# A change to a kernel

A Trainium2 kernel in raw Bass. Each change is traced through the code before it is run; then its result is given, and at the end why.

## The inputs

From the reference program:

~~~python
D_MODEL = 2048
BATCH = 1
SEQ = 256
DEPTH = 1
CHUNK = 64
HG_HEADS = 8
HG_DK = 128
HG_DV = 128
HG_WIDTH = HG_HEADS * HG_DV
AT_HEADS = 16
AT_DH = 64
AT_WIDTH = AT_HEADS * AT_DH
LEFT_CHUNKS = 8
BAND = (LEFT_CHUNKS + 1) * CHUNK
REL_CLIP = 256
N_REL = 2 * REL_CLIP + 1
D_FF = 4 * D_MODEL
N_BRANCH = 2
EPS = 1e-6
D_IN = 4 * HG_WIDTH + 3 * AT_WIDTH + N_BRANCH * D_MODEL
SPLIT_POINTS = (HG_WIDTH, 2 * HG_WIDTH, 3 * HG_WIDTH, 4 * HG_WIDTH,
                4 * HG_WIDTH + AT_WIDTH, 4 * HG_WIDTH + 2 * AT_WIDTH, 4 * HG_WIDTH + 3 * AT_WIDTH)
GRID_W = 64
GM_GROUPS = 8
GM_HEAD = 128
GM_WIDTH = GM_GROUPS * GM_HEAD
CHUNK_2 = 128
NA_HEADS = 16
NA_HEAD_DIM = 64
NA_WIDTH = NA_HEADS * NA_HEAD_DIM
NA_KR = 8
NA_KC = 16
IN_COLS = 2 * GM_WIDTH + 3 * NA_WIDTH + N_BRANCH * D_MODEL
D_FF_2 = 5504
CONV_W = 3
RMS_EPS = 1e-6
LN_EPS = 1e-5
NEG_INF = -1e30
_drawn_inputs = setup_inputs
def setup_inputs(seed=0):
    out = dict(first_inputs(seed))
    for name, value in second_inputs(seed + 1).items():
        if name != "x":
            out[name + "_2"] = value
    return out
def setup_inputs(seed=0):
    import zlib
    import numpy as np
    out = dict(_drawn_inputs(seed))
    spreads = {}
    factors = {'hg_norm_w': 6.794,
     'rel_bias': 5.947,
     'norm_mix_w': 4.459,
     'gm_ln_b_2': 8.0,
     'conv_b_2': 8.0,
     'norm_mlp_w': 8.0}
    for name, (base, spread) in spreads.items():
        noise = np.random.default_rng([zlib.crc32(name.encode()), seed]).standard_normal(out[name].shape)
        drawn = base * np.exp(spread * noise) if base else spread * noise
        out[name] = __import__('jax').numpy.asarray(drawn.astype(out[name].dtype))
    for name, factor in factors.items():
        out[name] = (out[name] * factor).astype(out[name].dtype)
    return out
~~~

## The kernel

This version passes the check below. Parts that the changes do not touch are left out, as marked.

~~~python
from contextlib import ExitStack
import concourse.bass as bass
import numpy as np
from concourse import mybir
F32 = mybir.dt.float32
F32R = mybir.dt.float32r
BF16 = mybir.dt.bfloat16
ALU = mybir.AluOpType
ACT = mybir.ActivationFunctionType
AX_X = mybir.AxisListType.X
ds = bass.ds
P = 128
T = 256
NT = T // P
D = 2048
KD = D // P
HEADS = 8
WIDTH = HEADS * P
FF1 = 4 * D // P
FF2 = 5504 // P
N_REL = 513
RPB_R, RPB_C = 15, 31
# ... lines 23 to 27 left out
NREL_COLS = 384
RPB_BACK = RPB_R * RPB_C - 1 - (10 * RPB_C + 63 + 15)
SLOTS = 5
LEAD = 4
RAW = 4
KB = 8
CHUNK = 512
OUT_ACT = 3 * D // 8
BLOCK = KB * P
class Phase:
    def __init__(self, name, before, iters, blocks, tiles, crosses, shapes=None):
        self.name, self.iters, self.blocks, self.tiles, self.crosses = name, iters, blocks, tiles, crosses
# ... lines 40 to 48 left out
    def block(self, i, b):
        return self.base + self.blocks * i + b
    def tile(self, i, t):
        return self.tbase + self.tiles * i + t
    def cross(self, i, c):
        return self.cbase + self.crosses * i + c
    def slot(self, i, b):
        return self.block(i, b) % SLOTS
    def landed(self, i, b):
        return (self.block(i, b) // SLOTS + 1) * 16
    def size(self, b):
        kt, cols = self.shapes.get(b, (KB, P))
        return kt * cols
    def source(self, i, b):
        return self.start + self.words * i + P * sum(self.size(c) for c in range(b))
class Step:
    def __init__(self, kind, group, t, value=0, half=0):
        self.kind, self.group, self.t, self.value, self.half = kind, group, t, value, half
# ... lines 67 to 79 stand in the diff
        "ffn1last": downs(FF1 // KB - 1),
        "ffn2first": [s for t in range(FF2 % KB) for s in up_steps(-1, t, 2)] + mixed_steps(0, 2, tail),
        "ffn2": mixed_steps(1, 2, downs(0)) + mixed_steps(2, 2, downs(1), 2),
        "ffn2last": downs(FF2 // KB - 1),
    }
# ... lines 85 to 101 stand in the diff
    for name, iters, blocks, tiles, crosses, shapes in plan:
        before = out[name] = Phase(name, before, iters, blocks, tiles, crosses, shapes)
    return out
# ... lines 105 to 114 left out
):
    ph = phases()
    last_phase = ph["ffn2last"]
    with ExitStack() as ctx:
        def sb(name, shape, dt=F32):
            return ctx.enter_context(nc.sbuf_tensor(name, shape, dt))
        def psum(name):
            return ctx.enter_context(nc.psum_tensor(name, [P, 512], F32))
        def sem(name):
            return ctx.enter_context(nc.semaphore(name))
        w_raw = [sb(f"w_raw{s}", [P, BLOCK]) for s in range(SLOTS)]
        w_hi = [sb(f"w_hi{s}", [P, BLOCK], F32R) for s in range(SLOTS)]
        w_lo = [sb(f"w_lo{s}", [P, BLOCK], F32R) for s in range(SLOTS)]
        hT = sb("hT", [P, KD, T])
        XU = sb("XU", [P, KD, 2 * T], F32R)
        XY = sb("XY", [P, KD, 2 * T], F32R)
        G = sb("G", [P, 2 * KD, T])
        Gf = G[:, :, :].rearrange("p a t -> p (a t)")
        U = G[:, 0:KD, :]
        squares = G[:, KD:2 * KD, :]
        sums = sb("sums", [P, 9, P], F32R)
        masks = sb("masks", [P, 9, P], BF16)
        ident = sb("ident", [P, P])
        ones = sb("ones", [P, P])
        cols = sb("cols", [P, P])
        convc = sb("convc", [P, 4, 2 * FF2])
        small = sb("small", [P, 64])
# ... lines 142 to 146 left out
        sqacc = sb("sqacc", [P, 2, T])
        sqb = sb("sqb", [P, 2, T])
        lg_hi = sb("lg_hi", [P, NT, P], F32R)
        lg_lo = sb("lg_lo", [P, NT, P], F32R)
        AT = sb("AT", [P, 3, P])
# ... lines 152 to 154 left out
        probs = sb("probs", [P, NT, 2, T])
        pT = sb("pT", [P, 4, P])
        bias = sb("bias", [P, 2, NREL_COLS])
        soft = sb("soft", [P, 4, 2, 2])
        acc = [psum("acc0"), psum("acc1")]
        acc_first = psum("acc_first")
        psE, psA, psT, psS, psX = (psum(n) for n in ("psE", "psA", "psT", "psS", "psX"))
        C_MIX1, C_MLP1, C_FIN1, C_MIX2, C_FFN2, C_FIN2, C_LB, C_LNG, C_LNB = 0, 16, 32, 48, 64, 80, 96, 112, 120
        eps_rms, eps_ln, hgw = small[:, 0:1], small[:, 1:2], small[:, 2:3]
# ... lines 164 to 166 left out
        tok_r1, tok_ln, tok_ms, tok_rs = (small[:, 40 + 2 * n:42 + 2 * n] for n in range(4))
        val_sum, val_mean, val_sq, val_rs = small[:, 48:52], small[:, 52:54], small[:, 54:56], small[:, 56:58]
        val_banks = [[acc[0], acc[1]], [psA, psE]]
        gain, shift = Gf[:, 0:WIDTH], Gf[:, WIDTH:2 * WIDTH]
# ... lines 171 to 178 left out
        def head2_bank(i, t):
            return acc[(7 * i + t) % 2]
        def values(a):
            return Gf[:, 24 * T + a * WIDTH:24 * T + (a + 1) * WIDTH]
# ... lines 183 to 191 stand in the diff
            j, half = divmod(b, 2)
            return i * 16 + (4 * (j // 2) + 2 * half + j % 2)
        def mixed_before(b, blocks):
            return [b // 2 - 1] if b and b % 2 == 0 else [b // 2] if b == blocks - 1 else []
# ... lines 196 to 199 left out
        def ring_half(group, n):
            return group % 2 * KB + n
        landed = [sem(f"landed{s}") for s in range(SLOTS)]
        hi_done, lo_ready, w_used = sem("hi_done"), sem("lo_ready"), sem("w_used")
        acc_free, cross_ready = sem("acc_free"), sem("cross_ready")
# ... lines 205 to 211 left out
        stat_done, rs_ready = sem("stat_done"), sem("rs_ready")
        names = {}
        def S(name):
            if name not in names:
                names[name] = sem(name)
            return names[name]
        TILE_CREDIT = 2
        block = ctx.enter_context(nc.Block())
        @block.sync
        def _(sp):
# ... lines 222 to 230 left out
            def load_x(q):
                sp.dma_start(hT[:, 2 * q:2 * q + 2, :], x_t[:, 2 * q:2 * q + 2, :]).then_inc(x_in[q], 16)
            def side(name, i, b):
                if name == "heads1" and b == 4:
                    offset = i * (2 * N_REL) + 1
                    sp.wait_ge(S("scores_read1"), i * 2)
                    sp.dma_start(bias[:, :, :], bass.AP(tensor=rel_bias.tensor, offset=offset,
                                                        ap=[[1, P], [N_REL, 2], [1, NREL_COLS]])).then_inc(S("bias1_in"), 16)
                if name == "ffn1last" and b == 0:
                    sp.dma_start(HS[:, 0:2, :, :].rearrange("p a b c -> p (a b c)"), w_s_t).then_inc(S("ws_in"), 16)
                    sp.dma_start(HS[:, 2:4, :, :].rearrange("p a b c -> p (a b c)"),
                                 bass.AP(tensor=mix_bias.tensor, offset=0, ap=[[0, P], [1, WIDTH]])).then_inc(S("bs_in"), 16)
                    sp.dma_start(kTop[:, 0:64], window).then_inc(S("bs_in"), 16)
# ... lines 244 to 249 stand in the diff
                    for r in range(2):
                        for h in range(2):
                            sp.dma_start(
                                bias[64 * r:64 * r + 64, h, :].rearrange("p (j k) -> p j k", k=64),
                                bass.AP(tensor=rpb_back.tensor,
                                        offset=offset + (h * RPB_R * RPB_C + r * RPB_C),
                                        ap=[[1, 64], [RPB_C, 6], [1, 64]])).then_inc(S("bias2_in"), 16)
            load_x(0)
            for name, p in ph.items():
                for i in range(p.iters):
                    for b in range(p.blocks):
                        load(name, p, i, b)
                        side(name, i, b)
                        if name == "vals1" and b < 5:
# ... lines 264 to 282 stand in the diff
                                            start=first and k == 0, stop=last and k == nk - 1 and k % 2 == 1,
                                            skip_group_check=True)
# ... lines 285 to 291 stand in the diff
                        high(k)
                        done = low(k)
# ... lines 294 to 301 stand in the diff
                hi = w_hi[s][:, :].rearrange("p (k n) -> p k n", k=2)
                lo = w_lo[s][:, :].rearrange("p (k n) -> p k n", k=2)
                pe.wait_ge(lo_ready, p.block(0, b) - RAW + 1)
                for k in range(2):
                    pe.wait_ge(*ready(k0 + k))
                    for a in range(NT):
                        bank, first, last = banks[a], k0 + k == 0, k0 + k == KD - 1
                        x_hi, x_lo = (X[:, k0 + k, T * n + a * P:T * n + (a + 1) * P] for n in range(2))
                        nc.tensor.matmul(bank[:, :], x_hi, hi[:, k, :], start=first, stop=False, skip_group_check=True)
                        nc.tensor.matmul(bank[:, :], x_hi, lo[:, k, :], start=False, stop=False, skip_group_check=True)
                        done = nc.tensor.matmul(bank[:, :], x_lo, hi[:, k, :], start=False, stop=last, skip_group_check=True)
                done.then_inc(w_used, 1)
# ... lines 314 to 327 left out
            def one_by_one(s, base):
                return lambda k: (s, base + k + 1)
# ... lines 330 to 462 left out
            def branches(name):
                p = ph[name]
                X = XY if name == "branch1" else XU
                x = name[-1]
                for i in range(p.iters):
                    for b in range(p.blocks):
# ... lines 469 to 478 stand in the diff
                for i in range(p.iters):
                    for b in range(p.blocks):
                        if b % 2 == 0:
                            bank_free(p, i, b // 2)
                        products(p, i, b, acc[b // 2 % 2], X, KB * (b % 2), b % 2 == 0, b % 2 == 1,
                                 operand=one_by_one(S(f"m_ready{name[-1]}"), 0) if b < 2 else None)
# ... lines 485 to 499 stand in the diff
                            rms_sum()
                        tile += s.half
                        continue
                    nk = FF2 % KB if s.group < 0 else KB
# ... lines 504 to 516 stand in the diff
            ffn("ffn1last", 0, XY, XU, S("act1_ready"))
            p = ph["gmv"]
            pe.wait_ge(acc_free, ph["ffn1last"].tile(0, KD - 3) + 1 + TILE_CREDIT)
            for b in range(p.blocks):
                c = b // (KD // 2)
                if b in (KD, 3 * KD // 2):
                    pe.wait_ge(S("gv_ready"), NT * (c - 1))
# ... lines 524 to 532 left out
            def mix(i):
# ... lines 534 to 537 left out
                for n in range(2 * NT):
                    h, a = i + n // NT, n % NT
                    done = nc.tensor.matmul(psA[:, n * P:(n + 1) * P], values(a)[:, h * P:(h + 1) * P],
                                            HS[:, 0:2, :, :].rearrange("p a b c -> p (a b c)")[:, ds(h * P, P)],
                                            start=True, stop=True)
                done.then_inc(S("mix_full"), 1)
# ... lines 544 to 549 left out
            }
            p = ph["heads2"]
            for i in range(p.iters):
# ... lines 553 to 576 stand in the diff
            act.dma_start(cols[:, :], columns).then_inc(v_in, 16)
            act.dma_start(ident[:, :], identity).then_inc(c_in, 16)
            act.preload_act_table_set("natural_log_exp_and_others")
            def round_block(p, i, b):
# ... lines 581 to 585 left out
                if p.block(i, c) >= RAW + SLOTS:
                    act.wait_ge(w_used, p.block(i, c) - SLOTS + 1)
                act.activation(w_hi[s][:, 0:n], w_raw[s][:, 0:n], ACT.Copy).then_inc(hi_done, 1)
            def copy_cross(p, i, c, b, bank):
                act.wait_ge(w_used, p.block(i, b) + 1)
                act.activation(cross[:, p.cross(i, c) % 2, :], bank[:, T:2 * T], ACT.Copy).then_inc(cross_ready, 1)
# ... lines 592 to 669 left out
            def high_of_attention(x, i, X):
                act.wait_ge(S(f"attended{x}"), i + 1)
                act.activation(X[:, ds(i + HEADS, 1), 0:T], psS[:, 0:T].rearrange("p (a t) -> p a t", a=1),
                               ACT.Copy).then_inc(S(f"ybh_ready{x}"), 1)
            for i in range(p.iters):
                for b in range(p.blocks):
# ... lines 676 to 696 left out
                    if b in (6, 8, 10, 12):
# ... lines 698 to 702 left out
                        act.activation(HS[:, 0, :, :], psE[:, :], ACT.Exp).then_inc(S("decay_exp"), 1)
# ... lines 704 to 708 left out
                    if b == 14:
                        act.wait_ge(S("top_full"), i + 1)
                        act.activation(AT[:, 1, :], psE[:, T:T + P], ACT.Copy).then_inc(S("top_copied"), 1)
                        round_next(p, i, b)
                    if b == 16:
                        act.wait_ge(S("o_full"), i + 1)
                        act.activation(wk(0), psE[:, 0:T], ACT.Copy).then_inc(S("o_copied"), 1)
# ... lines 716 to 728 stand in the diff
                p, x = ph[name], name[-1]
                act.wait_ge(S(f"gates_z{x}"), HEADS)
                for i in range(p.iters):
# ... lines 732 to 757 left out
            act.wait_ge(stat_done, 2)
            rstd(rs[:, :], psS[:, 0:T], D, eps_rms, rs1[:, :], rs_ready)
            def next_operand(p, j):
# ... lines 761 to 763 left out
                act.activation(sqb[:, 1, :], hT[:, j, :], ACT.Square,
                               scale=cols[:, C_FIN1 + j:C_FIN1 + j + 1]).then_inc(sq2_ready, 1)
            def ffn1(name, i):
                p, tile, c = ph[name], 0, 0
                for b, s in enumerate(FFN[name]):
# ... lines 769 to 775 stand in the diff
                        c += 1
                    if name == "ffn1last" and b:
                        next_operand(p, b - 1)
                    tile += s.half if s.kind == "up" else 1
# ... lines 780 to 784 left out
            def norms_one():
                act.wait_ge(stat_done, 3)
                link(act.activation(rs[:, :], psS[:, 0:T], ACT.Ln, bias=eps_rms, scale=1.0 / D))
                act.activation(rs1[:, :], rs[:, :], ACT.Exp, scale=-0.5).then_inc(S("rs1_ready"), 1)
# ... lines 789 to 835 left out
            for i in range(p.iters):
                for b in range(p.blocks):
# ... lines 838 to 844 left out
                    if b == 6:
                        act.wait_ge(S("ya_z2"), i + 1)
                        act.activation(XU[:, ds(i, 1), 0:T], work[:, 1:2, 0:T], ACT.Copy).then_inc(S("yah_ready2"), 1)
# ... lines 848 to 855 left out
                    if b == 13:
                        high_of_attention(2, i, XU)
            branches("branch2", XY)
# ... lines 859 to 873 stand in the diff
                if u.value == 0:
                    act.wait_ge(S("gate_conv"), n + 1)
                    act.activation(wk(4), wk(2), ACT.Silu).then_inc(S("gate_silu"), 1)
                else:
                    act.wait_ge(S("act2_z"), n + 1)
                    act.activation(XY[:, ring_half(u.group, u.t), 0:T], wk(5), ACT.Copy).then_inc(S("act2_hi"), 1)
            def ffn2(name, i, late):
                p, tile, c = ph[name], 0, 0
                for b, s in enumerate(FFN[name]):
                    round_block(p, i, b)
                    conv_late(*late)
                    late = (None, 0)
                    if b and complete(FFN[name][b - 1]):
# ... lines 887 to 889 left out
                        ch = n + u.value * FF2
                        act.activation(wk(2 + u.value), work[:, u.value, 0:T], ACT.Identity, scale=convc[:, 0, ds(ch, 1)],
                                       bias=convc[:, 3, ds(ch, 1)]).then_inc(S("conv_first"), 1)
# ... lines 893 to 915 stand in the diff
                act.wait_ge(S("out_scaled1"), c + 1)
                act.dma_start(out[0, P:2 * P, c * OUT_ACT:(c + 1) * OUT_ACT], part).then_inc(S("out_done"), 16)
        @block.gpsimd
        def _(pool):
            def add_square(n):
                pool.wait_ge(sq_ready, n + 1)
                nc.gpsimd.tensor_tensor(sqacc[:, 0, :], sqacc[:, 0, :], sqb[:, 0, :], ALU.add).then_inc(sq_added, 1)
                pool.wait_ge(sq_added, n + 1)
            def clear_sums():
                nc.gpsimd.memset(sqacc[:, :, :], 0.0).then_inc(S("sums_cleared"), 1)
                cleared[0] += 1
                pool.wait_ge(S("sums_cleared"), cleared[0])
            cleared = [0]
            nc.gpsimd.memset(ones[:, :], 1.0).then_inc(S("ones_set"), 1)
# ... lines 930 to 948 left out
            pool.wait_ge(stat_done, 1)
            clear_sums()
            out_projection("out1", 0)
            pool.wait_ge(stat_done, 2)
            clear_sums()
            p = ph["ffn1last"]
            for b in range(p.blocks):
                add_square(KD + b)
                pool.wait_ge(sq2_ready, b + 1)
                nc.gpsimd.tensor_tensor(sqacc[:, 1, :], sqacc[:, 1, :], sqb[:, 1, :], ALU.add).then_inc(sq2_added, 1)
                pool.wait_ge(sq2_added, b + 1)
# ... lines 960 to 972 stand in the diff
            V = nc.vector
            def mark(ins, s, value):
                ins.then_inc(s, 1)
                dve.wait_ge(s, value)
            def low_part(p, i, b):
# ... lines 978 to 981 left out
                dve.wait_ge(hi_done, p.block(i, c) - RAW + 1)
                V.tensor_tensor(w_lo[s][:, 0:n], w_raw[s][:, 0:n], w_hi[s][:, 0:n].bitcast(F32),
                                ALU.subtract).then_inc(lo_ready, 1)
            def tile_sum(p, i, c, b, t, bank, dst):
                dve.wait_ge(cross_ready, p.cross(i, c) + 1)
                mark(V.tensor_tensor(dst, bank[:, 0:T], cross[:, p.cross(i, c) % 2, :], ALU.add), acc_free,
                     p.tile(i, t) + 1 + TILE_CREDIT)
# ... lines 989 to 1047 left out
            def low_of_attention(x, i, X):
                dve.wait_ge(S(f"ybh_ready{x}"), i + 1)
                mark(V.tensor_tensor(X[:, ds(i + HEADS, 1), T:2 * T], psS[:, 0:T].rearrange("p (a t) -> p a t", a=1),
                                     X[:, ds(i + HEADS, 1), 0:T].bitcast(F32), ALU.subtract), S(f"yb_ready{x}"), i + 1)
# ... lines 1052 to 1063 left out
            for i in range(p.iters):
                for b in range(p.blocks):
# ... lines 1066 to 1104 left out
                    if b in (8, 10, 12, 14):
# ... lines 1106 to 1113 left out
                        if h:
                            ins = V.tensor_tensor(AT[:, 2 * a, :], AT[:, 2 * a, :], wk(8)[:, 0:P], ALU.add)
# ... lines 1116 to 1128 left out
                    if b in (11, 13, 15, 17):
                        n = (b - 11) // 2
                        tile_sum(p, i, 5 + n, b, 5 + n, bank, wk(8))
                        ins = V.tensor_tensor(G[:, ds(i * 4 + n, 1), :], work[:, 8:9, 0:T],
# ... lines 1133 to 1137 left out
                    if b == 12:
                        softmax_back(0, P, 1, i)
                    if b == 16:
# ... lines 1141 to 1153 stand in the diff
                    for b in range(p.blocks):
                        low_part(p, i, b)
                        j, half = divmod(b, 2)
# ... lines 1157 to 1169 left out
            def add_to_residual(p, i, b, t, bank, j):
                dve.wait_ge(w_used, p.block(i, b) + 1)
                h = hT[:, ds(j, 1), :]
                link(V.tensor_tensor(h, bank[:, 0:T].rearrange("p (a t) -> p a t", a=1), h, ALU.add))
                mark(V.tensor_tensor(h, bank[:, T:2 * T].rearrange("p (a t) -> p a t", a=1), h, ALU.add), acc_free,
                     p.tile(i, t) + 1 + TILE_CREDIT)
# ... lines 1176 to 1190 left out
            out_projection("out1", XY, 0, C_MLP1)
            dve.wait_ge(rs_ready, 2)
            def ffn1(name, i):
# ... lines 1194 to 1200 stand in the diff
                        n, at = made(name, i, s.group) + s.t, ring_half(s.group, s.t)
                        mark(V.scalar_tensor_tensor(wk(1), wk(0), 0.0, wk(0), ALU.max, ALU.mult), S("act1_z"), n + 1)
                        dve.wait_ge(S("act1_hi"), n + 1)
# ... lines 1204 to 1210 left out
                    tile += s.half if s.kind == "up" else 1
# ... lines 1212 to 1257 left out
            for i in range(p.iters):
                for b in range(p.blocks):
# ... lines 1260 to 1286 left out
                    if b in (7, 9, 11, 13):
                        n = (b - 7) // 2
                        tile_sum(p, i, 3 + n, b, 3 + n, bank, wk(8))
                        ins = V.tensor_tensor(G[:, ds(i * 4 + n, 1), :], work[:, 8:9, 0:T],
# ... lines 1291 to 1312 left out
            def ffn2(name, i, late):
                p, tile, c = ph[name], 0, 0
                for b, s in enumerate(FFN[name]):
                    low_part(p, i, b)
                    if late is not None:
                        low_product(*late)
                        late = None
                    if b and complete(FFN[name][b - 1]):
# ... lines 1321 to 1326 left out
                        ins = V.scalar_tensor_tensor(y, work[:, u.value, 2:T + 2], convc[:, 2, ds(ch, 1)], y, ALU.mult, ALU.add)
                        if u.value == 0:
                            mark(ins, S("gate_conv"), n + 1)
                        else:
                            link(ins)
                            dve.wait_ge(S("gate_silu"), n + 1)
                            mark(V.tensor_tensor(wk(5), wk(4), y, ALU.mult), S("act2_z"), n + 1)
# ... lines 1334 to 1367 stand in the diff
    half = b % 2
    if name == "heads1":
        t = b // 2
        starts = [1, 0, 3, 5, 4]
        col = starts[t] * WIDTH + i * P if t < 5 else (7 * WIDTH + (t - 5) // 2 * D + (t - 5) % 2 * P + i * (2 * P))
# ... lines 1373 to 1376 left out
    if name == "heads2":
        t = b // 2
        starts = [0, 3, 2]
        col = starts[t] * WIDTH + i * P if t < 3 else (5 * WIDTH + (t - 3) // 2 * D + (t - 3) % 2 * P + i * (2 * P))
# ... lines 1381 to 1389 left out
    step = FFN[name][b]
    if name.startswith("ffn1"):
        first = (i * 2 + step.group) * BLOCK
        if step.kind == "up":
            return part(a["w_up"][0], step.half * BLOCK, KB, first + step.t * P)
        return part(a["w_down"][0], first, KB, step.t * P)
# ... lines 1396 to 1404 stand in the diff
def shape_constants():
    t = np.arange(P)
    s_, t_ = t[:, None], t[None, :]
    sums = np.zeros((9, P, P), np.float32)
    masks = np.zeros((9, P, P), np.float32)
    sums[0] = s_ > t_
    sums[8] = s_ <= t_
# ... lines 1412 to 1425 left out
def columns_of(a):
    def cols(v):
# ... lines 1428 to 1433 left out
def kernel(**inputs):
    import concourse.bacc as bacc
    from concourse.bass_utils import run_bass_kernel_spmd
    nc = bacc.Bacc("TRN2", target_bir_lowering=False, num_devices=1, dynamic_dma_scratch_size=1024)
    a = {n: np.asarray(v) for n, v in inputs.items()}
    columns, constants = columns_of(a), shape_constants()
# ... lines 1440 to 1446 stand in the diff
    args.append(nc.dram_tensor("out_dram", (1, T, D), F32, kind="ExternalOutput").ap())
    two_blocks(nc, *args)
    r = run_bass_kernel_spmd(nc, [arrays], core_ids=[0])
    return r.results[0]["out_dram"]
~~~

## The check

Each version is built for the chip and then run in the instruction-level simulator with its race detector on. The run must end, and the outputs must be finite and agree with the reference within bounds. A version can fail by a data race, a semaphore race, a deadlock, NaN or inf, wrong values, a read of memory that it has not written, or a refusal by the build. The simulator fills memory that was never written with NaN and refuses most reads of bytes that still belong to an earlier tile.

## Change 1, to the kernel above

~~~diff
--- before.py
+++ after.py
@@ -67,13 +67,14 @@
 def up_steps(group, t, values):
     return [Step("up", group, t, value, half) for value in range(values) for half in range(2)]
 def mixed_steps(group, values, down, late=0):
-    share = len(down) // KB
+    share = -(-len(down) // KB)
+    late = max(late, KB * share - len(down))
     ends = [max(0, (t + 1) * share - late) for t in range(KB - 1)] + [len(down)]
     return [s for t in range(KB) for s in up_steps(group, t, values) + down[ends[t - 1] if t else 0:ends[t]]]
 def ffn_steps():
     def downs(group):
         return [Step("down", group, j) for j in range(KD)]
-    tail = [Step("down", -1, j) for j in range(0, KD, 2)]
+    tail = [Step("down", -1, j) for j in range(FF2 % KB * (D // CHUNK) // 2)]
     return {
         "ffn1first": [s for t in range(KB) for s in up_steps(0, t, 1)] + mixed_steps(1, 1, downs(0)),
         "ffn1": mixed_steps(2, 1, downs(1)) + mixed_steps(3, 1, downs(2)),
@@ -85,17 +86,21 @@
 FFN = ffn_steps()
 def ffn_counts(name):
     ups = sum(s.kind == "up" and s.half == 1 for s in FFN[name])
-    downs = sum((2 if s.group < 0 else 1) for s in FFN[name] if s.kind == "down")
+    downs = sum(s.kind == "down" for s in FFN[name]) if name.startswith("ffn1") else 0
     return len(FFN[name]), ups + downs, ups
+def down_units(step):
+    nk = FF2 % KB if step.group < 0 else KB
+    return [(u // nk, u % nk, nk) for u in (2 * step.t, 2 * step.t + 1)]
+def chunk_number(name, i, group, c):
+    return (0 if group < 0 else i * 2 + group + 1) * (D // CHUNK) + c
 def phases():
-    tail = {b: (FF2 % KB, 2 * P) for b, s in enumerate(FFN["ffn2first"]) if s.kind == "down"}
     plan = [("vals1", 1, 32, 0, 0, None), ("heads1", HEADS, 18, 9, 9, None), ("branch1", 2, 16, 16, 16, None), ("out1", 2, 16, 8, 0, None),
             ("ffn1first", 1, *ffn_counts("ffn1first"), None),
             ("ffn1", FF1 // KB // 2 - 1, *ffn_counts("ffn1"), None),
             ("ffn1last", 1, *ffn_counts("ffn1last"), None),
             ("gmv", 1, 32, 0, 0, None), ("heads2", HEADS, 14, 7, 7, None),
             ("branch2", 2, 16, 16, 16, None), ("out2", 2, 16, 8, 0, None),
-            ("ffn2first", 1, *ffn_counts("ffn2first"), tail),
+            ("ffn2first", 1, *ffn_counts("ffn2first"), None),
             ("ffn2", FF2 // KB // 2, *ffn_counts("ffn2"), None),
             ("ffn2last", 1, *ffn_counts("ffn2last"), None)]
     out, before = {}, None
@@ -183,9 +188,18 @@
         def wk(n):
             return work[:, n, 0:T]
         four_banks = [acc[0], acc[1], psT, psX]
-        def ffn_bank(name, t):
-            shift = -ffn_counts(name)[1] % 4 if name.endswith("first") else 0
+        def ffn_bank(p, i, t):
+            if p.name.startswith("ffn2"):
+                return up_banks[(p.tile(i, t) - ph["ffn2first"].tbase) % 3]
+            shift = -ffn_counts(p.name)[1] % 4 if p.name.endswith("first") else 0
             return four_banks[(t + shift) % 4]
+        up_banks = [acc[0], acc[1], acc_first]
+        down_banks = [[psT, psX], [psE, psA]]
+        final_row = Gf[:, NT * D:(NT + 1) * D]
+        final_last = Gf[:, (NT + 1) * D:(NT + 1) * D + NT * CHUNK]
+        square_sums = small[:, 48:56]
+        def token_part(a, c):
+            return Gf[:, a * D + c * CHUNK:a * D + (c + 1) * CHUNK]
         def complete(step):
             return step.kind == "up" and step.half == 1
         def gate_of(i, b):
@@ -244,6 +258,9 @@
                     sp.wait_ge(S("mz_ready1"), KD)
                     sp.dma_start(Gf[:, 0:2 * WIDTH],
                                  bass.AP(tensor=norm_rows.tensor, offset=0, ap=[[0, P], [1, 2 * WIDTH]])).then_inc(S("bs_in"), 16)
+                if name == "ffn2first" and b == 0:
+                    sp.wait_ge(S("mz_ready2"), KD)
+                    sp.dma_start(final_row, bass.AP(tensor=norm_rows.tensor, offset=2 * WIDTH, ap=[[0, P], [1, D]])).then_inc(S("bs_in"), 16)
                 if name == "heads2" and b == 4:
                     offset = i * (2 * RPB_R * RPB_C) + RPB_BACK
                     sp.wait_ge(S("scores_read2"), i * 2)
@@ -264,19 +281,20 @@
                             for q in ((1,), (2,), (3,), (4, 5), (6, 7))[b]:
                                 load_x(q)
             for c in range(2):
-                sp.wait_ge(S("out_scaled0"), c + 1)
+                sp.wait_ge(S("out_scaled0"), 2 * c + 1)
                 sp.dma_start(out[0, 0:P, c * D // 2:(c + 1) * D // 2], Gf[:, c * D // 2:(c + 1) * D // 2])\
                   .then_inc(S("out_done"), 16)
-            sp.wait_ge(S("out_scaled0"), 3)
+            sp.wait_ge(S("out_scaled0"), 4)
             sp.dma_start(out[0, P:2 * P, 2 * OUT_ACT:D], Gf[:, D + 2 * OUT_ACT:2 * D]).then_inc(S("out_done"), 16)
             sp.wait_ge(S("out_done"), 16 * 5)
         @block.tensor
         def _(pe):
-            def products(p, i, b, bank, X, k0, first, last, nk=KB, col=0, width=P, operand=None):
+            def products(p, i, b, bank, X, k0, first, last, nk=KB, col=0, width=P, operand=None, ks=None, used=1):
                 s = p.slot(i, b)
                 hi = w_hi[s][:, 0:nk * width].rearrange("p (k n) -> p k n", k=nk)
                 lo = w_lo[s][:, 0:nk * width].rearrange("p (k n) -> p k n", k=nk)
-                if col == 0:
+                ks = range(nk) if ks is None else ks
+                if col == 0 and ks[0] == 0:
                     pe.wait_ge(lo_ready, p.block(i, b) - RAW + 1)
                 def high(k):
                     return nc.tensor.matmul(bank[:, :], hi[:, k, col:col + P], X[:, k0 + k, :],
@@ -285,7 +303,7 @@
                 def low(k):
                     return nc.tensor.matmul(bank[:, 0:T], lo[:, k, col:col + P], X[:, k0 + k, 0:T],
                                             start=False, stop=last and k == nk - 1 and k % 2 == 0, skip_group_check=True)
-                for k in range(nk):
+                for k in ks:
                     if operand is not None:
                         pe.wait_ge(*operand(k0 + k))
                     if k % 2 == 0:
@@ -294,8 +312,8 @@
                     else:
                         low(k)
                         done = high(k)
-                if col + P == width:
-                    done.then_inc(w_used, 1)
+                if col + P == width and used:
+                    done.then_inc(w_used, used)
             def value_products(p, b, X, banks, ready):
                 c, k0 = b // (KD // 2), 2 * (b % (KD // 2))
                 s = p.slot(0, b)
@@ -469,10 +487,16 @@
                         pe.wait_ge(acc_free, p.tile(i, b) - 3 + TILE_CREDIT)
                         if b < 2:
                             pe.wait_ge(acc_free, p.tbase - 1 + b + TILE_CREDIT)
-                        if b == 1:
+                        if i + b == 0:
+                            pe.wait_ge(S(f"ya_ready{x}"), HEADS - 1)
+                            products(p, i, b, four_banks[0], X, 0, True, True, ks=range(KB - 1), used=0)
+                        elif i == 0 and b == 1:
                             pe.wait_ge(S(f"yb_ready{x}"), HEADS)
-                        products(p, i, b, four_banks[b % 4], X, KB * (b % 2), True, True,
-                                 operand=one_by_one(S(f"ya_ready{x}"), 0) if b == 0 else None)
+                            products(p, i, b, four_banks[1], X, KB, True, True, used=0)
+                            pe.wait_ge(S(f"ya_ready{x}"), HEADS)
+                            products(p, i, 0, four_banks[0], X, 0, True, True, ks=(KB - 1,), used=2)
+                        else:
+                            products(p, i, b, four_banks[b % 4], X, KB * (b % 2), True, True)
             def out_projection(name):
                 p = ph[name]
                 X = XU if name == "out1" else XY
@@ -485,15 +509,16 @@
             branches("branch1")
             out_projection("out1")
             def ffn_bank_free(p, i, t):
-                back = 1 if p.name.endswith("first") and t < 4 else 3
+                two = p.name.startswith("ffn2")
+                back = 1 if p.name.endswith("first") and t < (2 if two else 4) else 2 if two else 3
                 pe.wait_ge(acc_free, p.tile(i, t) - back + TILE_CREDIT)
-            def ffn(name, i, X, A, ready, finish=None, operand=None, sums=0):
+            def ffn(name, i, X, A, ready, operand=None, sums=0):
                 p, tile, waited = ph[name], 0, set()
                 for b, s in enumerate(FFN[name]):
                     if s.kind == "up":
                         if s.half == 0:
                             ffn_bank_free(p, i, tile)
-                        products(p, i, b, ffn_bank(name, tile), X, KB * s.half, s.half == 0, s.half == 1,
+                        products(p, i, b, ffn_bank(p, i, tile), X, KB * s.half, s.half == 0, s.half == 1,
                                  operand=operand if b < 2 else None)
                         if sums and b == 1:
                             pe.wait_ge(sq_added, sums)
@@ -504,13 +529,31 @@
                     if s.group not in waited:
                         pe.wait_ge(ready, made(name, i, s.group) + nk)
                         waited.add(s.group)
-                    for c in range(2 if s.group < 0 else 1):
+                    if name.startswith("ffn2"):
+                        token_downs(p, i, b, s, A)
+                    else:
                         ffn_bank_free(p, i, tile)
-                        products(p, i, b, ffn_bank(name, tile), A, ring_half(s.group, 0), True, True, nk,
-                                 c * P, 2 * P if s.group < 0 else P)
+                        products(p, i, b, ffn_bank(p, i, tile), A, ring_half(s.group, 0), True, True)
                         tile += 1
-                    if finish is not None and s.t >= 2:
-                        finish(s.t - 2)
+            def token_downs(p, i, b, s, A):
+                slot = p.slot(i, b)
+                hi = w_hi[slot][:, :].rearrange("p (k n) -> p k n", k=2)
+                lo = w_lo[slot][:, :].rearrange("p (k n) -> p k n", k=2)
+                pe.wait_ge(lo_ready, p.block(i, b) - RAW + 1)
+                for e, (c, k, nk) in enumerate(down_units(s)):
+                    g = chunk_number(p.name, i, s.group, c)
+                    if k == 0 and g >= 2:
+                        pe.wait_ge(S("chunk_out"), NT * (g - 1))
+                    for a in range(NT):
+                        bank = down_banks[g % 2][a]
+                        if k == 0 and s.group < 0:
+                            for j in range(4):
+                                nc.tensor.transpose(bank[:, j * P:(j + 1) * P], hT[:, 4 * c + j, a * P:(a + 1) * P], ident[:, :])
+                        x_hi, x_lo = (A[:, ring_half(s.group, k), T * n + a * P:T * n + (a + 1) * P] for n in range(2))
+                        nc.tensor.matmul(bank[:, :], x_hi, hi[:, e, :], start=k == 0 and s.group >= 0, stop=False, skip_group_check=True)
+                        nc.tensor.matmul(bank[:, :], x_hi, lo[:, e, :], start=False, stop=False, skip_group_check=True)
+                        done = nc.tensor.matmul(bank[:, :], x_lo, hi[:, e, :], start=False, stop=k == nk - 1, skip_group_check=True)
+                done.then_inc(w_used, 1)
             ffn("ffn1first", 0, XY, XU, S("act1_ready"), operand=one_by_one(x_ready, 0), sums=KD)
             for i in range(ph["ffn1"].iters):
                 ffn("ffn1", i, XY, XU, S("act1_ready"))
@@ -553,24 +596,10 @@
                 in_tiles(p, i, XY, after2, lambda t: head2_bank(i, t))
             branches("branch2")
             out_projection("out2")
-            def output_transposes(j):
-                pe.wait_ge(S("hw_ready"), j + 1)
-                bank = (psE, psA)[j % 2]
-                if j >= 2:
-                    pe.wait_ge(S("out_copied"), j - 1)
-                for a in range(NT):
-                    done = nc.tensor.transpose(bank[:, a * P:(a + 1) * P], sqb[:, j % 2, a * P:(a + 1) * P], ident[:, :])
-                done.then_inc(S("outT_full"), 1)
             ffn("ffn2first", 0, XU, XY, S("act2_ready"), operand=one_by_one(x_ready, 2 * KD), sums=3 * KD)
             for i in range(ph["ffn2"].iters):
                 ffn("ffn2", i, XU, XY, S("act2_ready"))
-            ffn("ffn2last", 0, XU, XY, S("act2_ready"), output_transposes)
-            output_transposes(KD - 2)
-            output_transposes(KD - 1)
-            pe.wait_ge(S("sqf_added"), KD)
-            for a in range(NT):
-                done = nc.tensor.matmul(psT[:, a:a + 1], sqacc[:, 0, a * P:(a + 1) * P], ones[:, 0:1], start=True, stop=True)
-            done.then_inc(S("out_sum"), 1)
+            ffn("ffn2last", 0, XU, XY, S("act2_ready"))
         @block.scalar
         def _(act):
             link = Link(act, act_step)
@@ -716,13 +745,15 @@
                         evac_pT(0, 1, i)
                         evac_pT(1, 1, i)
                         round_next(p, i, b)
+                        if i == HEADS - 1:
+                            act.preload_act_table_set("natural_log_exp_and_others")
                     if b == 17:
+                        high_of_attention(1, i, XY)
                         act.wait_ge(S("o_sum"), i + 1)
                         link(act.activation(wk(5), psE[:, 0:T], ACT.Ln, bias=eps_rms, scale=1.0 / P))
                         act.activation(wk(5), wk(5), ACT.Exp, scale=-0.5).then_inc(S("o_rstd"), 1)
                         act.wait_ge(S("ya_z1"), i + 1)
                         act.activation(XY[:, ds(i, 1), 0:T], work[:, 0:1, 0:T], ACT.Copy).then_inc(S("yah_ready1"), 1)
-                        high_of_attention(1, i, XY)
             def free_cross(p, i, t):
                 act.wait_ge(acc_free, p.tile(i, t) - 1 + TILE_CREDIT)
             def branches(name, X):
@@ -769,7 +800,7 @@
                     round_block(p, i, b)
                     if s.kind == "up" and s.half:
                         free_cross(p, i, tile)
-                        copy_cross(p, i, c, b, ffn_bank(name, tile))
+                        copy_cross(p, i, c, b, ffn_bank(p, i, tile))
                         n = made(name, i, s.group) + s.t
                         act.wait_ge(S("act1_z"), n + 1)
                         act.activation(XU[:, ring_half(s.group, s.t), 0:T], wk(1), ACT.Copy).then_inc(S("act1_hi"), 1)
@@ -859,15 +890,14 @@
             out_projection("out2", XU, 2, C_FFN2)
             act.wait_ge(stat_done, 5)
             rstd(rs[:, :], psS[:, 0:T], D, eps_rms, rs1[:, :], rs_ready)
-            def final_tile(p, j):
-                act.wait_ge(acc_free, p.tile(0, j) + 1 + TILE_CREDIT)
-                if j >= 2:
-                    act.wait_ge(S("sqf_added"), j - 1)
-                act.activation(wk(6 + j % 2), hT[:, j, :], ACT.Square).then_inc(S("sqf_ready"), 1)
-                if j >= 2:
-                    act.wait_ge(S("outT_full"), j - 1)
-                act.activation(sqb[:, j % 2, :], hT[:, j, :], ACT.Copy,
-                               scale=cols[:, C_FIN2 + j:C_FIN2 + j + 1]).then_inc(S("hw_ready"), 1)
+            def final_squares(c):
+                g = chunk_number("ffn2last", 0, FF2 // KB - 1, c)
+                for a in range(NT):
+                    act.wait_ge(S("chunk_out"), NT * g + a + 1)
+                    if NT * c + a >= 2:
+                        act.wait_ge(S("sqf_added"), NT * c + a - 1)
+                    act.activation(probs[:, a, :, :].rearrange("p b c -> p (b c)"), token_part(a, c), ACT.Square,
+                                   accum_out=square_sums[:, 4 * a + c:4 * a + c + 1]).then_inc(S("sqf_added"), 1)
             def conv_late(u, n):
                 if u is None:
                     return
@@ -893,23 +923,23 @@
                         late = (u, n)
                     if complete(s):
                         free_cross(p, i, tile)
-                        copy_cross(p, i, c, b, ffn_bank(name, tile))
+                        copy_cross(p, i, c, b, ffn_bank(p, i, tile))
                         c += 1
-                    if name == "ffn2last" and b:
-                        final_tile(p, b - 1)
-                    tile += s.half if s.kind == "up" else (2 if s.group < 0 else 1)
+                    if name == "ffn2last" and b and b % 4 == 0:
+                        final_squares(b // 4 - 1)
+                    tile += s.half if s.kind == "up" else 0
                 return late
             late = ffn2("ffn2first", 0, (None, 0))
             for i in range(ph["ffn2"].iters):
                 late = ffn2("ffn2", i, late)
             act.preload_act_table_set("natural_log_exp_and_others")
             ffn2("ffn2last", 0, late)
-            final_tile(ph["ffn2last"], KD - 1)
+            final_squares(D // CHUNK - 1)
             act.wait_ge(S("out_sum"), 1)
-            link(act.activation(small[:, 4:6], psT[:, 0:NT], ACT.Ln, bias=eps_rms, scale=1.0 / D))
+            link(act.activation(small[:, 4:6], tok_r1, ACT.Ln, bias=eps_rms, scale=1.0 / D))
             act.activation(small[:, 6:8], small[:, 4:6], ACT.Exp, scale=-0.5).then_inc(S("out_rstd"), 1)
             act.wait_ge(S("out_rstd"), 1)
-            act.wait_ge(S("out_copied"), KD)
+            act.wait_ge(S("out_copied"), NT * 3)
             for c in range(2):
                 part = Gf[:, D + c * OUT_ACT:D + (c + 1) * OUT_ACT]
                 act.activation(part, part, ACT.Copy, scale=small[:, 7:8]).then_inc(S("out_scaled1"), 1)
@@ -960,13 +990,6 @@
             pool.wait_ge(stat_done, 4)
             clear_sums()
             out_projection("out2", 2)
-            pool.wait_ge(stat_done, 5)
-            clear_sums()
-            p = ph["ffn2last"]
-            for b in range(p.blocks):
-                pool.wait_ge(S("sqf_ready"), b + 1)
-                nc.gpsimd.tensor_tensor(sqacc[:, 0, :], sqacc[:, 0, :], wk(6 + b % 2), ALU.add).then_inc(S("sqf_added"), 1)
-                pool.wait_ge(S("sqf_added"), b + 1)
         @block.vector
         def _(dve):
             link = Link(dve, dve_step)
@@ -1141,13 +1164,13 @@
                         dve.wait_ge(S("o_copied"), i + 1)
                         mark(V.tensor_tensor(wk(4), wk(0), wk(0), ALU.mult), S("o_sq"), i + 1)
                     if b == 17:
+                        low_of_attention(1, i, XY)
                         dve.wait_ge(S("o_rstd"), i + 1)
                         link(V.tensor_tensor(wk(0), wk(0), wk(5), ALU.mult))
                         mark(V.tensor_tensor(wk(0), wk(0), wk(3), ALU.mult), S("ya_z1"), i + 1)
                         dve.wait_ge(S("yah_ready1"), i + 1)
                         mark(V.tensor_tensor(XY[:, ds(i, 1), T:2 * T], work[:, 0:1, 0:T],
                                              XY[:, ds(i, 1), 0:T].bitcast(F32), ALU.subtract), S("ya_ready1"), i + 1)
-                        low_of_attention(1, i, XY)
             def branches(name, X):
                 p, x = ph[name], name[-1]
                 for i in range(p.iters):
@@ -1194,7 +1217,7 @@
                 p, tile, c = ph[name], 0, 0
                 for b, s in enumerate(FFN[name]):
                     low_part(p, i, b)
-                    bank = ffn_bank(name, tile)
+                    bank = ffn_bank(p, i, tile)
                     if s.kind == "up" and s.half:
                         tile_sum(p, i, c, b, tile, bank, wk(0))
                         link(V.tensor_tensor(wk(0), wk(0), rs[:, :], ALU.mult))
@@ -1334,34 +1357,47 @@
                             late = (n, at)
                     if complete(s):
                         z = work[:, s.value, 1:T + 1]
-                        tile_sum(p, i, c, b, tile, ffn_bank(name, tile), z)
+                        tile_sum(p, i, c, b, tile, ffn_bank(p, i, tile), z)
                         mark(V.tensor_tensor(z, z, rs[:, :], ALU.mult), S("conv_z"),
                              (made(name, i, s.group) + s.t) * 2 + s.value + 1)
                         c += 1
                     if s.kind == "down":
-                        for k in range(2 if s.group < 0 else 1):
-                            add_to_residual(p, i, b, tile + k, ffn_bank(name, tile + k), s.t + k)
-                        if name == "ffn2last" and s.t >= 3:
-                            copy_out(s.t - 3)
-                    tile += s.half if s.kind == "up" else (2 if s.group < 0 else 1)
+                        for c, k, nk in down_units(s):
+                            if k == nk - 1:
+                                chunk_out(p, i, b, s.group, c)
+                        if name == "ffn2last" and b and b % 4 == 0:
+                            for a in range(NT):
+                                weigh(a, b // 4 - 1, token_part(a, b // 4 - 1))
+                    tile += s.half if s.kind == "up" else 0
                 return late
-            def copy_out(j):
-                dve.wait_ge(S("outT_full"), j + 1)
-                o = Gf[:, 0:NT * D].rearrange("p (a n) -> p a n", a=NT)[:, :, j * P:(j + 1) * P]
-                mark(V.tensor_copy(o, (psE, psA)[j % 2][:, 0:T].rearrange("p (a n) -> p a n", a=NT)), S("out_copied"), j + 1)
+            def chunk_out(p, i, b, group, c):
+                dve.wait_ge(w_used, p.block(i, b) + 1)
+                g = chunk_number(p.name, i, group, c)
+                for a in range(NT):
+                    bank, h = down_banks[g % 2][a][:, :], token_part(a, c)
+                    mark(V.tensor_copy(h, bank) if group < 0 else V.tensor_tensor(h, bank, h, ALU.add), S("chunk_out"), NT * g + a + 1)
+            def weigh(a, c, dst):
+                if c < D // CHUNK - 1:
+                    dve.wait_ge(S("sqf_added"), NT * c + a + 1)
+                if a + c == 0:
+                    dve.wait_ge(S("bs_in"), 64)
+                mark(V.tensor_tensor(dst, token_part(a, c), final_row[:, c * CHUNK:(c + 1) * CHUNK], ALU.mult), S("out_copied"), NT * c + a + 1)
             late = ffn2("ffn2first", 0, None)
             for i in range(ph["ffn2"].iters):
                 late = ffn2("ffn2", i, late)
             ffn2("ffn2last", 0, late)
-            copy_out(KD - 3)
-            copy_out(KD - 2)
-            copy_out(KD - 1)
+            near = D - CHUNK
+            for a in range(NT):
+                weigh(a, D // CHUNK - 1, final_last[:, a * CHUNK:(a + 1) * CHUNK])
+            dve.wait_ge(S("sqf_added"), NT * (D // CHUNK))
+            mark(V.tensor_reduce(tok_r1, square_sums.rearrange("p (a c) -> p a c", a=NT), AX_X, ALU.add), S("out_sum"), 1)
             dve.wait_ge(S("out_rstd"), 1)
-            for c in range(2):
-                part = Gf[:, c * D // 2:(c + 1) * D // 2]
+            for c0, c1 in ((0, D // 2), (D // 2, near)):
+                part = Gf[:, c0:c1]
                 V.tensor_scalar(part, part, small[:, 6:7], None, ALU.mult).then_inc(S("out_scaled0"), 1)
-            rest = Gf[:, D + 2 * OUT_ACT:2 * D]
-            V.tensor_scalar(rest, rest, small[:, 7:8], None, ALU.mult).then_inc(S("out_scaled0"), 1)
+            for a in range(NT):
+                V.tensor_scalar(token_part(a, D // CHUNK - 1), final_last[:, a * CHUNK:(a + 1) * CHUNK], small[:, 6 + a:7 + a], None, ALU.mult)\
+                 .then_inc(S("out_scaled0"), 1)
 def weight_block(a, name, i, b):
     def part(w, row, ntiles, col, ncols=P):
         return w[row:row + ntiles * P, col:col + ncols].reshape(ntiles, P, ncols).transpose(1, 0, 2)
@@ -1396,9 +1432,7 @@
     first = 0 if step.group < 0 else (FF2 % KB) * P + (i * 2 + step.group) * BLOCK
     if step.kind == "up":
         return part(a["w_up_2"][0], step.half * BLOCK, KB, first + (step.t + step.value * FF2) * P)
-    if step.group < 0:
-        return part(a["w_down_2"][0], 0, FF2 % KB, step.t * P, 2 * P)
-    return part(a["w_down_2"][0], first, KB, step.t * P)
+    return np.concatenate([part(a["w_down_2"][0], first + k * P, 1, c * CHUNK, CHUNK) for c, k, nk in down_units(step)], axis=1)
 def weight_stream(a):
     return np.concatenate([np.ravel(weight_block(a, name, i, b))
                            for name, p in phases().items() for i in range(p.iters) for b in range(p.blocks)])
@@ -1440,7 +1474,7 @@
     arrays = {"weights": weight_stream(a), "x_t": a["x"][0].T.reshape(KD, P, T).transpose(1, 0, 2),
               "columns": columns["columns"], "conv_columns": columns["conv_columns"], "hg_norm": columns["hg_norm"],
               "rel_bias": a["rel_bias"], "w_s_t": a["gm_w_s_2"][0].transpose(2, 0, 1).reshape(P, WIDTH), "mix_bias": a["gm_b_s_2"],
-              "norm_rows": np.concatenate([a["gm_ln_g_2"], a["gm_ln_b_2"]], 1),
+              "norm_rows": np.concatenate([a["gm_ln_g_2"], a["gm_ln_b_2"], np.reshape(a["norm_final_2"], (1, -1))], 1),
               "rpb_back": a["na_rpb_2"][0].reshape(2 * HEADS, RPB_R * RPB_C)[:, ::-1]} | constants
     arrays = {f"in_{n}": np.ascontiguousarray(v) for n, v in arrays.items()}
     args = [nc.dram_tensor(n, a.shape, F32, kind="ExternalInput").ap() for n, a in arrays.items()]
~~~

### Trace

1. The diff, in order.
- `mixed_steps`/`ffn_steps`: share rounds up, `late` grows, and the tail is 3*4//2 = 6 down steps.
- `ffn_counts`, `down_units`, `chunk_number`, `phases`: ffn2 tiles are now ups only; blocks are all 1024 columns.
- `ffn_bank`: ffn2 ups rotate over acc0, acc1, acc_first. `down_banks` are psT/psX and psE/psA. `final_row` and `final_last` lie in Gf.
- Sync: DMA of `final_row` on `bs_in`; new output waits.
- `products` gains `ks`, `used`; `branches` splits block 0 around block 1.
- `ffn_bank_free` uses back 2; `token_downs` is new; output transposes and the psT sum go.
- Scalar: table preload, `high_of_attention` moved, `final_squares` with `accum_out` into small 48:56, new `out_copied` wait.
- Pool: final squares loop removed.
- Vector: `low_of_attention` moved; `chunk_out`, `weigh`, the reduce and scaling are new.
- Host: down weights as 512-column units; third row in `norm_rows`.

2. Step lists. FF2 = 43, so FF2 % KB = 3. The tail has 6 steps: share 1, late 2, ends 0,0,1,2,3,4,5,6, all placed once. For 16 downs, share is 2 and late is unchanged. For group -1, `down_units` gives u = 0..11 with nk = 3, so chunks end at u = 2, 5, 8, 11. With nk = 8, chunk c ends at step 4c+3. Chunk numbers run 0..3, 4..7 (ffn2 i=0 group 0), 8..11, 12..15, 16..19, and 20..23 in ffn2last (group 4). They are contiguous.

3. Host layout. Each `part(..., 1, c * CHUNK, CHUNK)` is (128,1,512). Two joined on axis 1 give (128,2,512), matching `rearrange("p (k n) -> p k n", k=2)` on 1024 columns. Row `first + k * P` is the row of the activation tile in `ring_half(s.group, k)`. These agree.

4. Can the split branch products deadlock or let a slot go early? Block 0 runs k = 0..6 with `used=0` after `ya_ready` 7, block 1 runs after `yb_ready` 8, then k = 7 runs after `ya_ready` 8 and adds 2 to `w_used`. Slots 0 and 1 of the phase are held until that increment. Block 1's lower part is waited for by `lo_ready` at `p.block - RAW + 1`, made four blocks ahead, so no vector step after block 0 is needed. k = 7 is odd: low, then high carrying stop. MATMULs complete in order, per the Trainium skill's TensorE page, so one increment of 2 covers both blocks. Closed.

5. Moved attention parts. ACT does `high_of_attention` first and DVE `low_of_attention` first; they meet at `ybh_ready1`. ACT's `o_sum` needs `o_sq`, marked by DVE at b == 16, before either move. No printed line makes `attended1` depend on `ya_ready1`; the PE order there is left out.

6. Up banks. ffn2first tile 0 takes acc0. `back = 1` gives acc_free >= tile+1, the mark of tile-2. out2 alternates `acc[b // 2 % 2]` over 8 tiles, so tile-2 was acc0. Tile 1 waits for out2's last tile, acc1. Tile 2 uses acc_first. Tile 3 returns to acc0 with back 2, needing acc_free >= tile, the mark of tile-3. The rotation counts from `ffn2first.tbase`, so phase changes keep it. The cross copy's wait `tile - 1 + TILE_CREDIT` covers tile-2 and crosses equal tiles now. Closed.

7. Down banks. Chunk g >= 2 waits `NT * (g - 1)`, exactly both marks of g-2. For group -1, chunk 0 ends at u = 2 in step 1 where e = 1 opens chunk 1 in the other banks; step 3 opens chunk 2 needing 2. DVE emits chunk 0 after `w_used` of step 1. No cycle. Last down blocks of every group are chunk ends, so DVE still waits for the XY half to be consumed before its `act2_z` permits an overwrite.

8. What does a chunk of group -1 hold? `chunk_out` for group < 0 is `V.tensor_copy(h, bank)`, so the residual must be in the bank. It enters by four `nc.tensor.transpose(bank[:, j * P:(j + 1) * P], hT[...], ident)`, then `matmul(bank[:, :], x_hi, hi[:, e, :], start=k == 0 and s.group >= 0)`, with start False. hT itself is final: out2's `acc_free` was waited for at ffn2first tile 1.

9. Do those adds reach all 512 columns? The Trainium skill's PSUM page says a first_mm write clears the written bits of the whole 2 KiB bank over its quadrants, not just its own columns, while keeping data; an fp32 transpose sets bits on its outputs. It also calls four packed transposes, all with the flag, fine only because nothing accumulates. Here something does. Tracing g = 0, a = 0 in psT with each transpose as its own group:
- j=0 sets columns 0..127.
- j=1 clears the bank, sets 128..255.
- j=2 clears, sets 256..383.
- j=3 clears, sets 384..511.
The first x_hi matmul finds bits clear on 0..383 and overwrites there; only 384..511 is added. The following matmuls accumulate on that product. So the residual vanishes on three quarters of each chunk.

10. Might the transposes carry no flag? No argument is given at the call. Without the flag, an fp32 transpose is a matmul that would add where bits are set, and psT still has bits set from branch2 products. j=0 would then add to old branch data. That also gives wrong numbers. Only clearing limited to the addressed columns would make it right, and the stated rule is the whole bank. No later line restores the residual: chunks 4..23 do `h = bank + h` on the token form in Gf, and hT is never read again. Result finite, since overwritten data are ordinary products.

11. Output tail. `bs_in` gets 16 four times, so 64 is right. `final_row` is Gf 4096..6143, `final_last` 6144..7167, inside 8192; the DMA waits `mz_ready2` KD. `final_squares(c)` waits `NT * g + a + 1`; `weigh` for c < 3 waits its square, and c = 3 goes to `final_last`, overwritten in place only after `sqf_added` 8. Scales mark `out_scaled0` 1 (0..1023), 2 (..1535), 3, 4; sync waits 1, 3, 4. ACT's 768-wide parts end at 1536 and need `out_copied` 6. Five DMAs make 80. The reduce reads [P,2,4] into [P,2]. Closed.

12. Operands. Transposes read fp32 SBUF into fp32 PSUM; x and weights are both F32R; `chunk_out` has one PSUM input. Legal.

13. Weighing. Orders and counts close. The step 9 loss is certain under the bank-wide bit rule and independent of schedule: three quarters of the residual is dropped before the final norm, far beyond a bound. The forecast is finite wrong values; the reservation is how finely the simulator clears bits.

Verdict before the run: it gives wrong values (chance of passing: 21 in 100).

### Result

The version failed with a data race.

~~~text
PsumBankConflict: PSUM bank conflict (core 0): DVE READ(acc0) and the earlier PE WRITE(acc0) both use PSUM bank 0, partitions 0-31, and nothing orders them: the earlier instruction is PE instruction #11919 and engine DVE is only synchronized with PE instructions through #11903.
Prior Instruction I-15641 :  PE Matmult out=[dt.float32@acc0_set:[[512, 128], [1, 512]]] in=[dt.float32r@XU_set+7680:[[8192, 128], [1, 512]], dt.float32r@w_hi0_set+896:[[1024, 128], [1, 128]]] start_tensor_calc=False stop_tensor_calc=True tile_size=(128, 128) tile_position=(0, 0)  update:S[w_used]++1
Current Instruction I-30692 : DVE TensorTensor wait:S[cross_ready]>=257 out=[dt.float32@work_set+1:[[2322, 128], [1, 256]]] in=[dt.float32@acc0_set:[[512, 128], [1, 256]], dt.float32@cross_set:[[512, 128], [1, 256]]] op=AluOpType.add  update:S[acc_free]++1
~~~

## Trying a fix

The DVE read is `tile_sum` in `ffn2`. Crosses before `ffn2first` number 72 + 32 + 16 + 48 + 56 + 32 = 256, so `cross_ready>=257` is its cross 0. The PE write is `w_hi0`, `XU_set+7680`, thus k = 7 of an upper half. Block 704 + 26 = 730 fits slot 0: tile 12, `acc0`, the first up tile after a down step. Its cross should be 12, hence a wait for 269. The added vector line `for c, k, nk in down_units(s)` overwrote the counter `c` with chunk 0, so the old count let DVE read early and choose a wrong `cross` half. The loop needs its own name; the scalar counter is untouched. Step 9's residual loss is independent and mended too: the bank needs one opening write, with the residual added afterwards.

~~~diff
--- before.py
+++ after.py
@@ -547,9 +547,10 @@
                     for a in range(NT):
                         bank = down_banks[g % 2][a]
+                        x_hi, x_lo = (A[:, ring_half(s.group, k), T * n + a * P:T * n + (a + 1) * P] for n in range(2))
+                        nc.tensor.matmul(bank[:, :], x_hi, hi[:, e, :], start=k == 0, stop=False, skip_group_check=True)
                         if k == 0 and s.group < 0:
                             for j in range(4):
-                                nc.tensor.transpose(bank[:, j * P:(j + 1) * P], hT[:, 4 * c + j, a * P:(a + 1) * P], ident[:, :])
-                        x_hi, x_lo = (A[:, ring_half(s.group, k), T * n + a * P:T * n + (a + 1) * P] for n in range(2))
-                        nc.tensor.matmul(bank[:, :], x_hi, hi[:, e, :], start=k == 0 and s.group >= 0, stop=False, skip_group_check=True)
+                                nc.tensor.matmul(bank[:, j * P:(j + 1) * P], hT[:, 4 * c + j, a * P:(a + 1) * P], ident[:, :],
+                                                 start=False, stop=False, skip_group_check=True)
                         nc.tensor.matmul(bank[:, :], x_hi, lo[:, e, :], start=False, stop=False, skip_group_check=True)
                         done = nc.tensor.matmul(bank[:, :], x_lo, hi[:, e, :], start=False, stop=k == nk - 1, skip_group_check=True)
@@ -1363,7 +1364,7 @@
                         c += 1
                     if s.kind == "down":
-                        for c, k, nk in down_units(s):
+                        for chunk, k, nk in down_units(s):
                             if k == nk - 1:
-                                chunk_out(p, i, b, s.group, c)
+                                chunk_out(p, i, b, s.group, chunk)
                         if name == "ffn2last" and b and b % 4 == 0:
                             for a in range(NT):
~~~

With its own loop name, `c` stays the cross count, so each DVE sum waits for its own cross copy, itself behind `w_used`. The first product now opens all 512 columns with `start`, and four identity matmuls add hT onto set bits, whichever columns a clear covers. A risk is mixing F32 and F32R matmuls in one group. A fault in left-out lines, such as another user of the `G` region given to `final_row`, could still show. Chance of passing: 77 in 100.

The patched version passed the check.

The pass confirms the two hunks together. The rename cures the race and gives up no overlap or part of the change. The hunk for step 9 was not run alone, so the residual loss is not proven; the patched version was not run on a chip. "choose a wrong `cross` half" is false for tile 12: 256 and 268 are both even. Tile 14 is the first to get the wrong half, with `c` at 1.

## Why change 1 failed

`tile_sum` turns `c` into its wait, `p.cross(i, c) + 1`, so the wait orders the sum behind its own scalar copy only while `c` counts the crosses finished so far. On a semaphore that only counts up, a wait for a count that the engine itself waited for long before orders nothing new.

Before change 1 nothing rebound `c` in the vector `ffn2`: its down loop ran over `k`, and the scalar copy's wait for `w_used` protected the read.

A chip could be harmed too. The Trainium skill's PSUM page says a VectorE read beside a TensorE write in one bank and quadrant raises a collision and mostly returns wrong data. The sum could also take an incomplete product or an old cross copy.

The trace in hindsight. No step set the loop header of the vector engine's down branch, `for c, k, nk in down_units(s):`, against the counter `c` of the same function. Step 6 closed the crosses with "crosses equal tiles now", assuming that each engine's `c` still counted them. Step 7 traced `chunk_out` without asking what its loop left in `c`. The printed code was enough: `c += 1` stands just above the loop, and `tile_sum(p, i, c, b, tile, ...)` reads `c` on the next up tile. The scalar `ffn2` has no such loop, so its count stays right and the engines diverge.

Steps 8 to 10 named a different fault, the four transposes ahead of an accumulating product. The race stopped the run, so that effect was not seen; it is likely real by the PSUM page's bank-wide clearing. The patched version does not have it: one full-width product opens the bank, and the residual is added to it by identity matmuls without `start`. Step 13 ranked that fault first without having checked the counter, and its "Orders and counts close" was false for `cross_ready`.

To carry over. When a change adds a loop inside a function that builds semaphore values from a running counter, check that no loop variable rebinds it, and recompute the first wait after the loop on each engine that keeps that count.
